# A change to a kernel

A Trainium2 kernel in raw Bass for eight cores. Each change is traced through the code before it is run; then its result is given, and at the end why.

## The inputs

From the reference program:

~~~python
D_MODEL = 1024
BATCH = 8
SEQ = 4096
DEPTH = 1
ATT_HEAD_DIM = 128
ATT_GROUPS = ((128, 1), (512, 4), (2048, 16))
ATT_N_GROUPS = 3
ATT_KV_HEADS = 4
ATT_Q_HEADS = ATT_N_GROUPS * ATT_KV_HEADS
ATT_Q_WIDTH = ATT_Q_HEADS * ATT_HEAD_DIM
ATT_KV_WIDTH = ATT_KV_HEADS * ATT_HEAD_DIM
ATT_BLOCK = 128
ROPE_THETA = 10000.0
M_HEADS = 4
M_HEAD_DIM = 256
M_WIDTH = M_HEADS * M_HEAD_DIM
M_CONV = 4
M_CHUNK = 128
IN_WIDTH = ATT_Q_WIDTH + 3 * ATT_KV_WIDTH + 3 * M_WIDTH + 2 * D_MODEL
LN_EPS = 1e-5
def setup_inputs(seed: int = 0) -> dict:
    key = jax.random.key(seed)
    ks = jax.random.split(key, 24)
    f32 = jnp.float32
    beta = (8.0 * DEPTH) ** -0.25
    def nrm(k, shape, scale):
        return jax.random.normal(k, shape, f32) * scale
    x = jax.random.normal(ks[0], (BATCH, SEQ, D_MODEL), f32)
    c = jax.random.normal(ks[1], (BATCH, D_MODEL), f32)
    offset = jax.random.randint(ks[2], (BATCH, 1), 0, 1024, dtype=jnp.int32)
    positions = (jnp.arange(SEQ, dtype=jnp.int32)[None, :] + offset).astype(jnp.int32)
    w_ada = nrm(ks[3], (DEPTH, D_MODEL, 3 * D_MODEL), D_MODEL ** -0.5)
    b_ada = nrm(ks[4], (DEPTH, 3 * D_MODEL), 0.02)
    w_in = nrm(ks[5], (DEPTH, D_MODEL, IN_WIDTH), D_MODEL ** -0.5)
    conv_w = nrm(ks[6], (DEPTH, M_CONV, M_WIDTH), M_CONV ** -0.5)
    conv_b = nrm(ks[7], (DEPTH, M_WIDTH), 0.02)
    w_qm = nrm(ks[8], (DEPTH, M_HEADS, M_HEAD_DIM, M_HEAD_DIM), M_HEAD_DIM ** -0.5)
    w_km = nrm(ks[9], (DEPTH, M_HEADS, M_HEAD_DIM, M_HEAD_DIM), M_HEAD_DIM ** -0.5)
    w_vm = nrm(ks[10], (DEPTH, M_HEADS, M_HEAD_DIM, M_HEAD_DIM), M_HEAD_DIM ** -0.5)
    w_if = nrm(ks[11], (DEPTH, 3 * M_WIDTH, 2 * M_HEADS), (3 * M_WIDTH) ** -0.5)
    b_i = nrm(ks[12], (DEPTH, M_HEADS), 0.1)
    b_f = 3.0 + nrm(ks[13], (DEPTH, M_HEADS), 0.5)
    b_if = jnp.concatenate([b_i, b_f], axis=-1)
    mh_norm_w = 1.0 + nrm(ks[14], (DEPTH, M_WIDTH), 0.02)
    skip_m = 1.0 + nrm(ks[15], (DEPTH, M_WIDTH), 0.02)
    w_pa = nrm(ks[16], (DEPTH, ATT_KV_WIDTH, D_MODEL), beta * ATT_KV_WIDTH ** -0.5)
    w_pm = nrm(ks[17], (DEPTH, M_WIDTH, D_MODEL), beta * M_WIDTH ** -0.5)
    w_out = nrm(ks[18], (DEPTH, D_MODEL, D_MODEL), beta * D_MODEL ** -0.5)
    ln_g = 1.0 + nrm(ks[19], (DEPTH, D_MODEL), 0.02)
    ln_b = nrm(ks[20], (DEPTH, D_MODEL), 0.02)
    return {'x': x, 'c': c, 'positions': positions, 'w_ada': w_ada, 'b_ada': b_ada,
            'w_in': w_in, 'conv_w': conv_w, 'conv_b': conv_b, 'w_qm': w_qm, 'w_km': w_km,
            'w_vm': w_vm, 'w_if': w_if, 'b_if': b_if, 'mh_norm_w': mh_norm_w, 'skip_m': skip_m,
            'w_pa': w_pa, 'w_pm': w_pm, 'w_out': w_out, 'ln_g': ln_g, 'ln_b': ln_b}
~~~

## The kernel

This version passes the check below. Parts that the changes do not touch are left out, as marked.

~~~python
import numpy as np
from contextlib import ExitStack
import concourse.bass as bass
import concourse.mybir as mybir
from concourse.bass_utils import run_bass_kernel_spmd
F32 = mybir.dt.float32
BF16 = mybir.dt.bfloat16
I32 = mybir.dt.int32
AF = mybir.ActivationFunctionType
ALU = mybir.AluOpType
AX = mybir.AxisListType
P = 128
D = 1024
BLK = 512
S_LEN = 4096
NBLK = S_LEN // BLK
NTILE = S_LEN // P
HALF = S_LEN // 2
# ... lines 19 to 29 left out
CK_XM0, CK_XM1, CK_ZM0, CK_ZM1, CK_ZA, CK_OM0, CK_OM1, \
    CK_GA0, CK_GA1, CK_GM0, CK_GM1, CK_PA, CK_PM0, CK_PM1, CK_OUT0, CK_OUT1 = range(16)
NCHUNK = 16
W_IN_COL = (6, 7, 8, 9, 5, 10, 11, 12, 13, 14, 15)
# ... lines 34 to 48 left out
        return [], [("GATE", q - 10)]
    return [("XM", 0, q - 2)] if q > 1 else [], []
def rope_due(n):
    return n - 2 if n > 33 or n < 32 and n % 16 > 1 else None
def chunk_fill(a, t):
# ... lines 54 to 60 stand in the diff
        for part in stage0_keys(a):
            names += part
    for st in range(NSTAGE):
        for q in range(12):
            for part in slot_keys(st, q):
                names += part
    order = [(key, "D" if key[0] in ("QK", "GATE") else "A") for key in names]
    for a in range(NBLK):
        if a:
# ... lines 70 to 77 stand in the diff
            order += [(key, "D" if key[0] == "OUT" else "A") for key in keys if key is not None]
        order += [(("PA", a, j), "D") for j in range(8)]
        if a + 1 < NBLK:
            order += [(("XM", a + 1, j), "A") for j in range(8)]
    order += [(("PM", NBLK - 1, j), "D") for j in range(8)]
    order += [(("OUT", NBLK - 1, c, t), "D") for c in range(2) for t in range(4)]
    pos, emptier, count = {}, [], []
    n = {"A": 0, "D": 0}
    for i, (key, eng) in enumerate(order):
# ... lines 87 to 92 left out
LAST_OF_CHUNK = {
    CK_ZA: lambda a: ("ZA", a, 3),
    CK_XM0: lambda a: ("XM", a, 3), CK_XM1: lambda a: ("XM", a, 7), CK_ZM0: lambda a: ("ZM", a, 3),
    CK_ZM1: lambda a: ("ZM", a, 7), CK_OM0: lambda a: ("OM", a, 0, 3), CK_OM1: lambda a: ("OM", a, 1, 3),
    CK_GA0: lambda a: ("GA", a, 3), CK_GA1: lambda a: ("GA", a, 7), CK_GM0: lambda a: ("GM", a, 3),
    CK_GM1: lambda a: ("GM", a, 7), CK_PA: lambda a: ("PA", a, 7), CK_PM0: lambda a: ("PM", a, 3),
    CK_PM1: lambda a: ("PM", a, 7), CK_OUT0: lambda a: ("OUT", a, 0, 3), CK_OUT1: lambda a: ("OUT", a, 1, 3),
}
def weight_order():
    seq = [(0, CK_XM0), (0, CK_XM1)]
    for a in range(NBLK):
        if a:
# ... lines 105 to 112 stand in the diff
W_SEQ = weight_order()
W_POS = {key: i for i, key in enumerate(W_SEQ)}
def w_buf(i):
    return i % 2
def att_tile(g, st, q, jj):
    h, half = divmod(st, 2)
    krow = 4 if h % 2 == 0 else 0
    grp, j4 = divmod(q, 4)
    kt, kt0 = g.QK[half][:, krow, :], g.QK[0][:, krow, :]
    if grp == 0:
        t = 4 * j4 + jj
        own, first, back = slice(t * P, (t + 1) * P), t == 0, slice(15 * P, 16 * P)
        both = slice((t - 1) * P, (t + 1) * P)
        vi, vprev = t, 15
    elif grp == 1:
        own, first, back = slice(j4 * BLK + jj, (j4 + 1) * BLK, 4), j4 == 0, slice(3 * BLK + jj, HALF, 4)
        both = slice((j4 - 1) * BLK + jj, (j4 + 1) * BLK, 4)
        vi, vprev = 16 + 4 * j4 + jj, 16 + 12 + jj
    else:
        c = 4 * j4 + jj
        own, first, back = slice(c, HALF, 16), True, slice(c, HALF, 16)
        both = None
        vi, vprev = 32 + c, 32 + c
    queries = g.QK[half][:, 1 + grp, own]
    v_own = g.Vr[st % 3][:, vi, :]
    if not first:
        step = 4 if grp == 1 else 1
        return queries, kt[:, own], v_own, kt[:, both], None, g.Vr[st % 3][:, vi - step, :]
    if half:
        return queries, kt[:, own], v_own, None, kt0[:, back], g.Vr[(st - 1) % 3][:, vprev, :]
    return queries, kt[:, own], v_own, None, None, None
def lacks_before(st, q, jj):
    grp, j4 = divmod(q, 4)
    return st % 2 == 0 and (grp == 2 or (grp == 1 and j4 == 0) or (grp == 0 and j4 == 0 and jj == 0))
class Names:
    pass
def build_nc():
# ... lines 150 to 152 left out
    def din(name, shape, dt=F32):
        return nc.dram_tensor(name, list(shape), dt, kind="ExternalInput").ap()
# ... lines 155 to 184 left out
    g.vd = nc.dram_tensor("vd", [4, S_LEN, 128], BF16).ap()
    g.hd = nc.dram_tensor("hd", [NBLK, P, 8, BLK], BF16).ap()
# ... lines 187 to 199 left out
    g.ident_b = sb("ident_b", [P, 128], BF16)
# ... lines 201 to 229 left out
    g.QK = [sb("QK%d" % i, [P, 5, HALF], BF16) for i in range(2)]
    after_QK = place["at"]
    v_at = place["at"]
    g.Vr = [sb("Vr%d" % i, [P, 48, 128], BF16) for i in range(3)]
# ... lines 234 to 245 left out
    qk_bytes = 5 * HALF * 2
# ... lines 247 to 251 left out
    g.vst = [g.QK[i][:, 0, :].rearrange("p (r c) -> p r c", r=4) for i in range(2)]
# ... lines 253 to 279 left out
    g.hT = sb("hT", [P, 8, BLK], BF16)
# ... lines 281 to 286 left out
    gmT = sb("gmT", [P, 8, BLK], BF16)
# ... lines 288 to 293 left out
    g.og = g.zs
    g.ogT = sb("ogT", [P, 4, BLK], BF16)
    g.yminT = sb("yminT", [P, 8, BLK], BF16)
# ... lines 297 to 300 left out
    g.xcT = sb("xcT", [P, 8, BLK], BF16)
    g.zmT = sb("zmT", [P, 8, BLK], BF16)
    g.om = sb("om", [P, 4, D], BF16)
    g.qkmT = [sb("qmT", [P, 8, BLK], BF16), sb("kmT", [P, 8, BLK], BF16)]
# ... lines 305 to 321 left out
    g.gT = [sb("gaT", [P, 8, BLK], BF16), gmT]
    g.mT = sb("mT", [P, 8, BLK], BF16)
    g.xr = [sb("xr%d" % i, [P, D], F32) for i in range(4)]
# ... lines 325 to 328 left out
    with ExitStack() as st:
        def sem(name):
            return st.enter_context(nc.semaphore(name))
        g.b012 = st.enter_context(nc.psum_tensor("b012", [P, 1536], F32))
        g.b3 = st.enter_context(nc.psum_tensor("b3", [P, 512], F32))
        g.pj = [st.enter_context(nc.psum_tensor("pj%d" % i, [P, 512], F32)) for i in range(2)]
        g.tA = st.enter_context(nc.psum_tensor("tA", [P, 1024], BF16))
        g.tB = st.enter_context(nc.psum_tensor("tB", [P, 1024], BF16))
        s.const = [sem("d_const%d" % i) for i in range(14)]
# ... lines 338 to 342 left out
        s.wst = [sem("d_wst%d" % i) for i in range(2)]
        s.wqk = [sem("d_wqk%d" % i) for i in range(4)]
        s.wv = sem("d_wv")
        s.xt = [sem("d_xt%d" % i) for i in range(XT_RING)]
# ... lines 347 to 352 stand in the diff
        s.xr = [sem("d_xr%d" % i) for i in range(4)]
        s.y = [sem("d_y%d" % i) for i in range(4)]
        s.ada = sem("pe_ada")
        s.gsl = sem("pe_gate_slice")
# ... lines 357 to 361 left out
        s.pv = sem("pe_pv")
        s.ogt = sem("pe_ogt")
# ... lines 364 to 372 left out
        s.apj = sem("act_pj")
# ... lines 374 to 378 left out
        s.ogc = sem("act_ogc")
# ... lines 380 to 392 left out
        s.sma = sem("dve_masked")
# ... lines 394 to 399 left out
        s.dh = sem("dve_h")
# ... lines 401 to 403 left out
        s.dfin = sem("dve_final")
# ... lines 405 to 430 left out
def tensor_program(e, g, s):
    def room(key):
        i = POS[key] - 2
        if i >= 0:
            e.wait_ge(s.apj if EMPTIER[i] == "A" else s.dpj, COUNT[i])
        return ring_bank(g, key)
    def weights(a, ck):
        i = W_POS[(a, ck)]
        e.wait_ge(s.wst[w_buf(i)], 16 * (i // 2 + 1))
        return g.wst[w_buf(i)]
    def project(key, w, c0, lhs_tokens=None):
        ps = room(key)
        for k in range(8):
            if lhs_tokens is None:
                m = e.matmul(ps, w[:, k, c0:c0 + 128], g.hT[:, k, :], start=k == 0, stop=k == 7)
            else:
                m = e.matmul(ps, g.hT[:, k, lhs_tokens], w[:, k, :], start=k == 0, stop=k == 7)
        m.then_inc(s.pj)
# ... lines 449 to 456 left out
    def v_tile(a, r):
        if r == 0:
            e.wait_ge(s.apj, COUNT[POS[("X", a, 7)]])
# ... lines 460 to 462 left out
        for k in range(8):
            m = e.matmul(ps, g.hT_all[:, k, a * BLK + r:(a + 1) * BLK:4], g.wst[1][:, k, :], start=k == 0, stop=k == 7)
        m.then_inc(s.pj)
    def rope_transposes(n):
# ... lines 467 to 469 left out
        for i in range(4):
            m = e.transpose(g.tB[:, n % 2 * 512 + i * 128:n % 2 * 512 + (i + 1) * 128],
                            g.qr[n % 3][:, i * 128:(i + 1) * 128], g.ident_b[:])
        m.then_inc(s.tq)
    def qk_tile(n):
        h, t = divmod(n, 32)
# ... lines 476 to 498 left out
    def fold(mi):
# ... lines 500 to 503 left out
        for j in range(8):
            h, dc = divmod(j, 2)
# ... lines 506 to 510 left out
    def fill(keys):
        for key in keys:
            if key[0] == "X":
                x_tile(key[1], key[2])
            elif key[0] == "V":
                v_tile(key[1], key[2])
            elif key[0] == "QK":
                qk_tile(key[1])
            elif key[0] == "GATE":
                gate_tile(key[1])
            else:
                if key[2] == 0:
                    e.wait_ge(s.hT, 16)
                project(key, weights(0, CK_XM0 + key[2] // 4), key[2] % 4 * 128)
    e.wait_ge(s.asilu, 1)
    for k in range(8):
# ... lines 527 to 531 left out
        m.then_inc(s.ada)
# ... lines 533 to 535 left out
    m.then_inc(s.ada)
# ... lines 537 to 548 left out
    m.then_inc(s.ada)
    rope_transposes(14)
    rope_transposes(15)
    def scores(G):
        st, q = divmod(G, 12)
# ... lines 554 to 557 left out
        for jj in range(4):
            pr = 2 * G + jj // 2
            if jj % 2 == 0 and pr > 2:
                e.wait_ge(s.sma, 2 * (pr - 2))
# ... lines 562 to 571 left out
    def p_transposes(G):
        st, q = divmod(G, 12)
        e.wait_ge(s.ex, 4 * G + 4)
        e.wait_ge(s.pc, G)
        for jj in range(4):
            for part in range(2):
                if part == 0 and lacks_before(st, q, jj):
                    continue
                m = e.transpose(g.tA[:, (4 * part + jj) * 128:(4 * part + jj + 1) * 128],
                                g.Pb[G % 2][:, jj, part * 128:(part + 1) * 128], g.ident_b[:])
        m.then_inc(s.tp)
# ... lines 583 to 589 stand in the diff
            _, _, v_own, _, _, v_before = att_tile(g, st, q, jj)
            out = g.b3[:, jj * 128:(jj + 1) * 128]
            if v_before is not None:
                e.matmul(out, g.PT[G % 2][:, jj, :], v_before, start=True, stop=False)
            m = e.matmul(out, g.PT[G % 2][:, 4 + jj, :], v_own, start=v_before is None, stop=True)
        m.then_inc(s.pv)
    scores(0)
    for G in range(NQUAD):
# ... lines 598 to 609 stand in the diff
            rope_transposes(30)
            rope_transposes(31)
    values(NQUAD - 1)
    e.wait_ge(s.oe, NQUAD)
    def chunk_tiles(name, ck, a, first):
        w = weights(a, ck)
        for jj in range(4):
            project((name, a, first + jj), w, jj * 128)
    def pm_tiles(a):
        e.wait_ge(s.em, 16 * (a + 1))
        for c in range(2):
            w = weights(a, CK_PM0 + c)
# ... lines 622 to 626 left out
    def out_half(key, part):
# ... lines 628 to 630 left out
        w = weights(a, CK_OUT0 + c)
# ... lines 632 to 636 left out
    def gate_half(key, part):
        name, a, j = key
        w = weights(a, (CK_GA0 if name == "GA" else CK_GM0) + j // 4)
# ... lines 640 to 644 left out
    def fill_half(key, part):
        if key is None:
            return
        if key[0] == "OUT":
# ... lines 649 to 651 left out
    def qkm_tiles(a, lo, hi):
        for i in range(lo, hi):
            h, ec, m_ = i // 4, i // 2 % 2, i % 2
            ps = room(("QKM", a, i))
            wb = g.wk_b if m_ else g.wq_b
# ... lines 657 to 662 stand in the diff
        else:
            e.wait_ge(s.cst, 32 * a)
        for c in range(4):
            for j in range(8):
# ... lines 667 to 678 left out
    def chunk_inputs(a, t):
# ... lines 680 to 699 left out
        if t == 0:
            e.wait_ge(s.apj, COUNT[POS[("QKM", a, 15)]])
# ... lines 702 to 708 left out
    def state(a, t, h):
        ci = 4 * a + t
        tb = t % 2
        if h == 0:
            e.wait_ge(s.apj, COUNT[POS[("KM", a, t, 1)]])
# ... lines 714 to 723 left out
    def sums(a, t, h):
# ... lines 725 to 730 left out
        if n > 1:
            e.wait_ge(s.dh, 4 * (n - 1))
# ... lines 733 to 737 left out
    def chunk_steps(a, t):
        f = chunk_fill(a, t)
        for h in range(4):
            fill_half(f[2 + h // 2], h % 2)
            state(a, t, h)
# ... lines 743 to 759 stand in the diff
        for j in range(8):
            ps = room(("PA", a, j))
            for k in range(4):
                m = e.matmul(ps, w[:, k, j * 128:(j + 1) * 128], g.ogT[:, k, :], start=k == 0, stop=k == 3)
            m.then_inc(s.pj)
    def hidden_transposes(a, p):
# ... lines 766 to 769 left out
        for jj in range(2):
            for t in range(4):
                j = 2 * p + jj
                m = e.transpose(g.tA[:, jj * 512 + t * 128:jj * 512 + (t + 1) * 128],
                                g.hn[:, t, j * 128:(j + 1) * 128], g.ident_b[:])
        m.then_inc(s.ht)
    def xm_tiles(a, lo, hi):
        if lo == 0:
            e.wait_ge(s.hT, 16 * (a + 1))
        for j in range(lo, hi):
            project(("XM", a, j), weights(a, CK_XM0 + j // 4), j % 4 * 128)
    for i in range(3):
        e.wait_ge(s.wsmall[i], 16)
    for a in range(NBLK):
        if a:
            pm_tiles(a - 1)
        chunk_tiles("ZM", CK_ZM0, a, 0)
        chunk_tiles("ZM", CK_ZM1, a, 4)
# ... lines 788 to 799 stand in the diff
                e.wait_ge(s.dg, 17 * a + 2)
                e.transpose(g.b3[0:16, 128:256], g.gv4[:], g.ident_f).then_inc(s.gt)
            if i == 5:
                e.wait_ge(s.dg, 17 * a + 4)
                e.matmul(g.b3[:, 64:80], g.ones_f[0:16, :], g.mx16[0:16, 16:32], start=True, stop=True).then_inc(s.gt)
# ... lines 805 to 812 stand in the diff
            if a + 1 < NBLK:
                xm_tiles(a + 1, 2 * p, 2 * p + 2)
    pm_tiles(NBLK - 1)
    for c in range(2):
        for t in range(4):
            for part in range(2):
                out_half(("OUT", NBLK - 1, c, t), part)
def scalar_program(e, g, s):
    def full(key):
        e.wait_ge(s.pj, POS[key] + 1)
        return ring_bank(g, key)
# ... lines 824 to 830 left out
    def qk_copy(n):
        h, t = divmod(n, 32)
# ... lines 833 to 835 left out
        if n == 32:
            for i in range(4):
                e.wait_ge(s.vst[i], 16 * NBLK)
        e.wait_ge(s.tq, n + 1)
        e.copy(g.QK[t // 16][:, row:row + 4, t % 16 * P:(t % 16 + 1) * P],
               g.tB[:, n % 2 * 512:n % 2 * 512 + 512].rearrange("p (r j) -> p r j", r=4)).then_inc(s.cq)
    def xm_copy(a, j):
        if a and j == 0:
            e.wait_ge(s.halo_out, 8 * a)
        e.copy(g.xmT[:, j, 3:515], full(("XM", a, j))).then_inc(s.apj)
    def fill(keys):
        for key in keys:
            if key[0] == "X":
# ... lines 849 to 851 left out
                e.activation(g.hT_all[:, k, a * BLK:(a + 1) * BLK], full(key), AF.Identity,
                             bias=g.sh[:, k:k + 1], scale=g.sc1[:, k:k + 1]).then_inc(s.apj)
            elif key[0] == "V":
                _, a, r = key
                if r == 0 and a > 1:
                    for h in range(4):
                        e.wait_ge(s.vst[h], 16 * (a - 1))
                e.copy(g.vst[a % 2][:, r, :], full(key)).then_inc(s.apj)
            elif key[0] == "QK":
                if rope_due(key[1]) is not None:
                    qk_copy(rope_due(key[1]))
            elif key[0] == "XM":
                xm_copy(0, key[2])
        if keys and keys[-1][0] == "V" and keys[-1][2] == 3 and keys[-1][1] + 1 < NBLK:
            x_norm(keys[-1][1] + 1)
    e.wait_ge(s.const[3], 16)
    e.activation(g.siluc[:], g.cTs[:], AF.Silu).then_inc(s.asilu)
    for c in range(4):
        for i, dst in enumerate((g.sinT, g.cosT)):
            e.wait_ge(s.dang, 12 * c + 6 * (i + 1))
            e.activation(dst[:, 8 * c:8 * c + 8, :], g.angQ[:], AF.Sin).then_inc(s.trig)
    e.wait_ge(s.pset, 3)
    x_norm(0)
    for a in range(4):
        for part in stage0_keys(a):
            fill(part)
    qk_copy(14)
# ... lines 879 to 888 stand in the diff
    def p_copy(G):
        st, q = divmod(G, 12)
        lo = sum(lacks_before(st, q, jj) for jj in range(4))
        e.wait_ge(s.tp, G + 1)
        if G > 1:
            e.wait_ge(s.pv, G - 1)
        e.copy(g.PT[G % 2][:, lo:8, :], g.tA[:, lo * 128:1024].rearrange("p (t j) -> p t j", j=128)).then_inc(s.pc)
    def o_copy(G):
        e.wait_ge(s.pv, G + 1)
        e.copy(g.Ot[G % 4][:, :, 0:128], g.b3[:].rearrange("p (t j) -> p t j", j=128)).then_inc(s.oe)
# ... lines 899 to 912 stand in the diff
            qk_copy(30)
            qk_copy(31)
    o_copy(NQUAD - 1)
    def conv_silu(a, j):
        if a and j == 0:
            e.wait_ge(s.ae, 8 * a)
        e.wait_ge(s.cv, 32 * a + 4 * j + 4)
        e.activation(g.xcT[:, j, :], g.cacc[j % 2][:], AF.Silu, bias=g.convb[:, j:j + 1]).then_inc(s.axc)
    def zm_silu(a, j):
        if a and j == 0:
            e.wait_ge(s.em, 16 * a)
        e.activation(g.zmT[:, j, :], full(("ZM", a, j)), AF.Silu).then_inc(s.apj)
    def qkm_copy(a, i):
        if a and i == 0:
            e.wait_ge(s.num, 16 * a)
        h, ec, m_ = i // 4, i // 2 % 2, i % 2
        ps = full(("QKM", a, i))
        if m_ == 0:
# ... lines 931 to 936 stand in the diff
        name, a, j = key
        if a and j == 0:
            last = ("PA" if name == "GA" else "PM", a - 1, 7)
            e.wait_ge(s.dpj, COUNT[POS[last]])
        e.activation(g.gT[0 if name == "GA" else 1][:, j, :], full(key), AF.Sigmoid).then_inc(s.apj)
    def chunk_inputs(a, t):
# ... lines 943 to 949 left out
        for hp in range(2):
            ps = full(("VM", a, t, hp))
# ... lines 952 to 955 left out
            m.then_inc(s.apj)
            fill_out(f[hp])
        for hp in range(2):
            e.mul(g.kt[tb][:, hp * 512:(hp + 1) * 512], full(("KM", a, t, hp)), 1.0 / 16.0).then_inc(s.apj)
# ... lines 960 to 980 left out
            e.wait_ge(s.axc, 8 * (a + 1))
        if j > 1:
            e.wait_ge(s.em, 16 * a + 2 * (j - 2) + 1)
        e.activation(g.cacc[j % 2][:], g.xcT[:, j, :], AF.Identity, scale=g.skipc[:, j:j + 1]).then_inc(s.ae)
# ... lines 985 to 998 stand in the diff
        e.wait_ge(s.ga, 3 * a + 1)
# ... lines 1000 to 1012 stand in the diff
        for t in range(4):
            f = chunk_fill(a, t)
            chunk_inputs(a, t)
            state_scaled(a, t, 0)
            state_scaled(a, t, 1)
            fill_out(f[2])
            state_scaled(a, t, 2)
            state_scaled(a, t, 3)
            fill_out(f[3])
            if t:
# ... lines 1023 to 1037 stand in the diff
        for p in range(4):
            if a + 1 < NBLK:
                xm_copy(a + 1, 2 * p)
                xm_copy(a + 1, 2 * p + 1)
            if p < 3:
                skip_term(a, 2 * p + 2)
                skip_term(a, 2 * p + 3)
def vector_program(e, g, s):
    def full(key):
        e.wait_ge(s.pj, POS[key] + 1)
        return ring_bank(g, key)
# ... lines 1049 to 1061 left out
    def rope(n):
        t = n % 32
        ps = full(("QK", n))
# ... lines 1065 to 1073 left out
        e.tensor_tensor(t2v[:, :, 1, :], psv[:, :, 0, :], sb1, ALU.mult).then_inc(s.dpj)
        if n > 2:
            e.wait_ge(s.tq, n - 2)
        e.wait_ge(s.rp, 2 * n + 2)
        e.wait_ge(s.dpj, COUNT[POS[("QK", n)]])
        e.tensor_tensor(g.qr[n % 3][:], g.t1[:], g.t2[:], ALU.add).then_inc(s.rq)
    def gate_row(i):
        ps = full(("GATE", i))
        e.tensor_tensor(g.gate_bc[:, i * 512:(i + 1) * 512], ps, g.gate_bc[:, i * 512:(i + 1) * 512],
                        ALU.add).then_inc(s.dpj)
    def fill(keys):
        for key in keys:
            if key[0] == "QK":
                rope(key[1])
            elif key[0] == "GATE":
                gate_row(key[1])
        if keys and keys[-1][0] == "V" and keys[-1][2] == 3 and keys[-1][1] + 1 < NBLK:
            x_stats(keys[-1][1] + 1)
    e.wait_ge(s.const[0], 16)
    e.tensor_copy(g.ident_b[:], g.ident_f).then_inc(s.dset)
    e.tensor_copy(g.triU_b[:], g.tri_f).then_inc(s.dset)
    e.wait_ge(s.const[2], 16)
    e.tensor_copy(g.pos_f[:], g.pos_i[:]).then_inc(s.dset)
    e.wait_ge(s.const[1], 16)
    e.wait_ge(s.dset, 3)
    for c in range(4):
# ... lines 1100 to 1103 left out
        for i in range(2):
            src = g.angT if i == 0 else g.angT2
# ... lines 1106 to 1111 left out
            e.tensor_scalar(g.angQ[:], src[:], INV2PI, None, ALU.mult).then_inc(s.dang)
# ... lines 1113 to 1117 left out
            e.scalar_tensor_tensor(g.angQ[:], g.angQ[:], -TWO_PI, src[:], ALU.mult, ALU.add).then_inc(s.dang)
# ... lines 1119 to 1121 left out
    e.wait_ge(s.ada, 8)
    for piece in range(4):
        src = g.b012[0:1, piece * 512:(piece + 1) * 512] if piece < 3 else g.b3[0:1, :]
        e.tensor_copy(g.adarow[0:1, piece * 512:(piece + 1) * 512], src).then_inc(s.arow)
    e.wait_ge(s.const[4], 16)
    e.wait_ge(s.ada, 9)
# ... lines 1128 to 1142 left out
    e.wait_ge(s.ada, 10)
# ... lines 1144 to 1151 left out
    def masked(G):
        st, q = divmod(G, 12)
# ... lines 1154 to 1157 left out
        for jj in range(4):
# ... lines 1159 to 1163 left out
            e.tensor_tensor_reduce(g.sm[G % 2][:, jj, lo:256], g.b012[:, c0 + lo:c0 + 256], g.mask[:, lo:256],
                                   -(128.0 ** -0.5), 3.0e38, ALU.add, ALU.min,
                                   g.Ot[G % 4][:, jj, 128:129]).then_inc(s.sma)
    e.wait_ge(s.const[13], 16)
# ... lines 1168 to 1170 left out
    for G in range(NQUAD):
        before, after = slot_keys(G // 12, G % 12)
        if G + 1 < NQUAD:
            masked(G + 1)
        fill(before)
        fill(after)
        if G == 84:
            e.wait_ge(s.pv, 72)
            for k in range(8):
                e.tensor_scalar(g.sbc[:, k, :], g.ones_f, g.gatec[:, k:k + 1], None, ALU.mult).then_inc(s.dset2)
            e.wait_ge(s.const[12], 16)
    def conv(a, j):
        ca = g.cacc[j % 2]
        n = 32 * a + 4 * j
        if j == 0:
            e.wait_ge(s.halo_in, a + 1)
            if a == 0:
                e.wait_ge(s.const[7], 16)
            else:
                e.wait_ge(s.em, 16 * a)
        e.wait_ge(s.apj, COUNT[POS[("XM", a, j)]])
# ... lines 1192 to 1198 left out
    def pm_out(a, j):
        ps = full(("PM", a, j))
# ... lines 1201 to 1207 left out
    def out_rows(key):
        _, a, c, t = key
        i = 4 * c + t
        ps = full(("OUT", a, c, t))
        if i < 2:
            e.wait_ge(s.mt, 8 * (a + 1))
        else:
            e.wait_ge(s.dfin, 28 * a + i - 1)
# ... lines 1216 to 1218 left out
        e.wait_ge(s.xr[t], 16 * (a + 1))
        e.wait_ge(s.dpj, COUNT[POS[("OUT", a, c, t)]])
        xh = g.xr[t][:, c * 512:(c + 1) * 512]
        e.scalar_tensor_tensor(xh, xh, ALPHA, g.u1[i % 2][:], ALU.mult, ALU.add).then_inc(s.dfin)
    def out_stats(a):
        n = 28 * a
        e.wait_ge(s.dfin, n + 8)
        if a:
            e.wait_ge(s.prs3, 2 * a)
        for t in range(4):
            for hf in range(2):
                e.bn_stats(g.bn3[:, t, hf, :], g.xr[t][:, hf * 512:(hf + 1) * 512]).then_inc(s.dfin)
            e.wait_ge(s.dfin, n + 8 + 3 * t + 2)
            e.bn_aggr(g.mv3[:, t, :], g.bn3[:, t].rearrange("p a b -> p (a b)")).then_inc(s.dfin)
    def out_final(a, t):
        n = 28 * a + 20 + 2 * t
        if t == 0:
            e.wait_ge(s.prs3, 2 * (a + 1))
            if a == 0:
                e.wait_ge(s.const[10], 16)
                e.wait_ge(s.const[11], 16)
        e.wait_ge(s.dfin, n)
        e.scalar_tensor_tensor(g.xr[t][:], g.xr[t][:], g.mv3[:, t, 0:1], g.lng_bc[:], ALU.subtract,
                               ALU.mult).then_inc(s.dfin)
        e.wait_ge(s.dfin, n + 1)
        e.scalar_tensor_tensor(g.xr[t][:], g.xr[t][:], g.rs3[:, t:t + 1], g.lnb_bc[:], ALU.mult,
                               ALU.add).then_inc(s.dfin)
# ... lines 1246 to 1273 left out
    def hidden(a, t, h):
# ... lines 1275 to 1277 left out
        if h == 0:
            if t == 0:
                e.wait_ge(s.apj, COUNT[POS[("OM", a, 1, 3)]])
            if ci > 1:
                e.wait_ge(s.ah, 4 * (ci - 1))
            if ci:
                e.wait_ge(s.dh, 16 * ci)
# ... lines 1285 to 1287 left out
        e.tensor_scalar(dc[:, 4 + h:5 + h], ps[:, 256:257], -1.0, None, ALU.mult).then_inc(s.dh)
        e.wait_ge(s.dh, n + 1)
        e.scalar_tensor_tensor(dc[:, h:h + 1], ps[:, 256:257], dc[:, 4 + h:5 + h],
                               g.gx4[:, 32 + 4 * t + h:33 + 4 * t + h], ALU.max, ALU.max).then_inc(s.dh)
        e.wait_ge(s.dh, n + 2)
        e.reciprocal(dc[:, 8 + h:9 + h], dc[:, h:h + 1]).then_inc(s.dh)
        e.wait_ge(s.dh, n + 3)
        e.scalar_tensor_tensor(g.hg[tb][:, h * 256:(h + 1) * 256], ps[:, 0:256], dc[:, 8 + h:9 + h],
                               g.om[:, t, h * 256:(h + 1) * 256], ALU.mult, ALU.mult).then_inc(s.dh)
    def hidden_stats(a, t):
# ... lines 1298 to 1304 left out
        for h in range(4):
            e.wait_ge(s.dh, 4 * (4 * ci + h + 1))
# ... lines 1307 to 1310 left out
    def fill_out(key):
        if key is not None and key[0] == "OUT":
            out_rows(key)
    def hidden_out(a, j):
# ... lines 1315 to 1320 left out
        elif a:
            e.wait_ge(s.dfin, 28 * a - 20)
        e.scalar_tensor_tensor(g.u1[j % 2][:], g.tA[:, j % 2 * 512:(j % 2 + 1) * 512], g.mhw[:, j:j + 1],
# ... lines 1324 to 1326 left out
    for a in range(NBLK):
# ... lines 1328 to 1333 left out
        if a:
            e.wait_ge(s.dh, 64 * a)
# ... lines 1336 to 1398 left out
        e.wait_ge(s.apj, COUNT[POS[("ZA", a, 3)]])
        if a:
            e.wait_ge(s.ogt, 2 * a)
        e.tensor_tensor(g.og[:].rearrange("p r (h d) -> p h r d", h=4),
                        g.MO[:, 0:16, 0:128].rearrange("p (h r) d -> p h r d", h=4),
                        g.zs[:].rearrange("p r (h d) -> p h r d", h=4), ALU.mult).then_inc(s.fin)
        for t in range(4):
# ... lines 1406 to 1409 left out
            score_mask(a, t)
            state(a, t, 0)
            state(a, t, 1)
            fill_out(f[2])
# ... lines 1414 to 1419 stand in the diff
            hidden(a, t, 2)
            hidden(a, t, 3)
            fill_out(f[5])
# ... lines 1423 to 1436 stand in the diff
    for j in range(8):
        pm_out(a, j)
    for c in range(2):
        for t in range(4):
            out_rows(("OUT", a, c, t))
    out_stats(a)
    for t in range(4):
        out_final(a, t)
def gpsimd_program(e, g, s):
# ... lines 1446 to 1449 left out
    e.dma_start(out=g.mask[:], in_=g.mg12_d[:, 0:256]).then_inc(s.const[13], 16)
# ... lines 1451 to 1459 left out
    def cast(ck):
        if ck <= CK_GM1:
            src, k = g.w_in[:, W_IN_COL[ck] * 512:(W_IN_COL[ck] + 1) * 512], 8
        elif ck == CK_PA:
            src, k = g.w_pa, 4
        elif ck in (CK_PM0, CK_PM1):
            c = ck - CK_PM0
            src, k = g.w_pm[:, c * 512:(c + 1) * 512], 8
        else:
            c = ck - CK_OUT0
# ... lines 1470 to 1480 stand in the diff
        if G in (15, 20, 25, 30):
            e.wait_ge(s.pv, G)
            if G == 15:
                e.wait_ge(s.pj, POS[("QK", 31)] + 1)
            head_weights(2, [G // 5 - 3])
        if G in (40, 45, 50, 55):
            e.wait_ge(s.pv, G)
# ... lines 1488 to 1491 left out
    for i, (dst, src) in enumerate(((g.wq_b, g.w_qm), (g.wk_b, g.w_km), (g.wv_b, g.w_vm))):
        e.dma_start(out=dst[:], in_=src.rearrange("h (c p) e -> p h c e", p=P)).then_inc(s.wsmall[i], 16)
# ... lines 1494 to 1497 left out
    def halo(a):
# ... lines 1499 to 1503 left out
        for j in range(8):
            e.wait_ge(s.apj, COUNT[POS[("XM", a, j)]])
            e.tensor_copy(g.halo[:, j, 0:3], g.xmT[:, j, 512:515]).then_inc(s.halo_out)
    def out_rstd(a):
        e.wait_ge(s.dfin, 28 * a + 20)
# ... lines 1509 to 1531 left out
    for a in range(NBLK):
# ... lines 1533 to 1536 left out
        if a + 1 < NBLK:
            halo(a + 1)
    out_rstd(NBLK - 1)
def sync_program(e, g, s):
# ... lines 1541 to 1543 left out
    late = [(g.lng_bc[:], g.ln_g[0:1, :].partition_broadcast(P)),
            (g.lnb_bc[:], g.ln_b[0:1, :].partition_broadcast(P)),
            (g.gate_bc[:], g.b_ada[0:1, 2 * D:3 * D].partition_broadcast(P))]
    def ada_slice(k):
        if k > 3:
            e.wait_ge(s.ada, k - 3)
# ... lines 1550 to 1561 left out
    def rows(a, t):
        return slice(a * BLK + t * P, a * BLK + (t + 1) * P)
# ... lines 1564 to 1567 left out
    def h_store(a):
        e.wait_ge(s.apj, COUNT[POS[("X", a, 7)]])
        e.dma_start(out=g.hd[a], in_=g.hT_all[:, :, a * BLK:(a + 1) * BLK]).then_inc(s.hst[a], 16)
    def v_store(a):
        e.wait_ge(s.apj, COUNT[POS[("V", a, 3)]])
        for h in range(4):
            e.dma_start(out=g.vd[h, a * BLK:(a + 1) * BLK, :].rearrange("(i r) d -> i r d", r=4),
                        in_=g.vst[a % 2][:, :, h * 128:(h + 1) * 128]).then_inc(s.vst[h], 16)
    def v_load(st, grp):
        h, half = divmod(st, 2)
        src = g.vd[h, half * HALF:(half + 1) * HALF, :]
# ... lines 1579 to 1586 stand in the diff
                        in_=src.rearrange("(n i r) d -> i n (r d)", n=4, r=4)).then_inc(s.vl[1], 16)
        else:
            e.dma_start(out=dst[:, 32:48, :].rearrange("p c d -> p (c d)"),
                        in_=src.rearrange("(i c) d -> i (c d)", c=16)).then_inc(s.vl[2], 16)
    def load_weights(i):
        a, ck = W_SEQ[i]
        if a == 0:
            e.wait_ge(s.cast[ck], 16)
        if i > 1:
            b, before = W_SEQ[i - 2]
            e.wait_ge(s.pj, POS[LAST_OF_CHUNK[before](b)] + 1)
        e.dma_start(out=g.wst[w_buf(i)][:].rearrange("p k n -> p (k n)"), in_=g.wbf[ck]).then_inc(s.wst[w_buf(i)], 16)
# ... lines 1599 to 1603 left out
    def o_store(G):
        st, q = divmod(G, 12)
        h, half = divmod(st, 2)
        grp, j4 = divmod(q, 4)
        e.wait_ge(s.oe, G + 1)
        src = g.Ot[G % 4][:]
        out = g.od[grp, h, half * HALF:(half + 1) * HALF, :]
        if grp == 0:
            out = out[j4 * BLK:(j4 + 1) * BLK, :].rearrange("(t p) c -> p t c", p=P)
        elif grp == 1:
            out = out[j4 * BLK:(j4 + 1) * BLK, :].rearrange("(i r) c -> i r c", r=4)
        else:
            out = out.rearrange("(i c) e -> i c e", c=16)[:, 4 * j4:4 * j4 + 4, :]
        e.dma_start(out=out, in_=src).then_inc(s.od[G % 4], 16)
    for i, (dst, src) in enumerate(consts[:5]):
        e.dma_start(out=dst, in_=src).then_inc(s.const[i], 16)
# ... lines 1620 to 1629 left out
    e.wait_ge(s.ada, 8)
    e.dma_start(out=g.wif_s[:], in_=g.w_if.rearrange("(c p) g -> p c g", p=P)).then_inc(s.wifT[0], 16)
    for i, (dst, src) in enumerate(consts[5:]):
        e.dma_start(out=dst, in_=src).then_inc(s.const[5 + i], 16)
# ... lines 1634 to 1642 left out
    for grp in range(3):
        v_load(0, grp)
    for G in range(NQUAD):
        st, q = divmod(G, 12)
        if st == 0:
# ... lines 1648 to 1650 left out
                    x_load(T)
                h_store(a)
            if q % 3 == 1:
                v_store(a)
            if q == 11:
# ... lines 1656 to 1670 stand in the diff
            e.wait_ge(s.dpj, COUNT[POS[("PM", a - 1, 7)]])
        for i in range(3):
# ... lines 1673 to 1703 stand in the diff
    i = np.arange(128)[:, None]
    p = np.arange(128)[None, :]
    mg0 = np.zeros((128, 4, 5, 128), np.float32)
    for r in range(4):
# ... lines 1708 to 1723 left out
    invf = np.broadcast_to(invf[None, :], (128, 64)).copy()
# ... lines 1725 to 1768 left out
~~~

## The check

Each version is built for the chip and then run in the instruction-level simulator with its race detector on. The run must end, and the outputs must be finite and agree with the reference within bounds. A version can fail by a data race, a semaphore race, a deadlock, NaN or inf, wrong values, a read of memory that it has not written, or a refusal by the build. The simulator fills memory that was never written with NaN and refuses most reads of bytes that still belong to an earlier tile.

## Change 1, to the kernel above

~~~diff
--- before.py
+++ after.py
@@ -54,7 +54,8 @@
     gates = [("GA", a, j) for j in range(8)] + [("GM", a, j) for j in range(8)]
     if a == 0:
         return [None, None] + gates[4 * t:4 * t + 4]
-    return ([("OUT", a - 1, c, r) for c in range(2) for r in range(4)] + gates)[6 * t:6 * t + 6]
+    rows = [("OUT", a - 1, c, r) for c in range(2) for r in range(4)]
+    return (rows[:4] + gates[:4] + rows[4:] + gates[4:])[6 * t:6 * t + 6]
 def ring_table():
     names = []
     for a in range(4):
@@ -70,8 +71,11 @@
             order += [(("PM", a - 1, j), "D") for j in range(8)]
         order += [(("ZM", a, j), "A") for j in range(8)]
         order += [(("ZA", a, r), "A") for r in range(4)]
+        order += [(("OM", a, 0, t), "A") for t in range(2)]
         for i in range(8):
-            order += [(("QKM", a, 2 * i), "A"), (("QKM", a, 2 * i + 1), "A"), (("OM", a, i // 4, i % 4), "A")]
+            order += [(("QKM", a, 2 * i), "A"), (("QKM", a, 2 * i + 1), "A")]
+            if i < 6:
+                order += [(("OM", a, (i + 2) // 4, (i + 2) % 4), "A")]
         for t in range(4):
             f = chunk_fill(a, t)
             keys = [("VM", a, t, 0), f[0], ("VM", a, t, 1), f[1], ("KM", a, t, 0), ("KM", a, t, 1)] + f[2:]
@@ -105,8 +109,10 @@
             seq += [(a - 1, CK_PM0), (a - 1, CK_PM1)]
         seq += [(a, ck) for ck in (CK_ZM0, CK_ZM1, CK_ZA, CK_OM0, CK_OM1)]
         if a:
-            seq += [(a - 1, CK_OUT0), (a - 1, CK_OUT1)]
-        seq += [(a, ck) for ck in (CK_GA0, CK_GA1, CK_GM0, CK_GM1, CK_PA)]
+            seq += [(a - 1, CK_OUT0), (a, CK_GA0), (a - 1, CK_OUT1)]
+        else:
+            seq += [(a, CK_GA0)]
+        seq += [(a, ck) for ck in (CK_GA1, CK_GM0, CK_GM1, CK_PA)]
         if a + 1 < NBLK:
             seq += [(a + 1, CK_XM0), (a + 1, CK_XM1)]
     return seq + [(NBLK - 1, ck) for ck in (CK_PM0, CK_PM1, CK_OUT0, CK_OUT1)]
@@ -347,6 +353,7 @@
         s.hst = [sem("d_h_store%d" % i) for i in range(NBLK)]
         s.vst = [sem("d_v_store%d" % i) for i in range(4)]
         s.vl = [sem("d_v_load%d" % i) for i in range(3)]
+        s.vlp = [sem("d_v_load_pool%d" % i) for i in range(3)]
         s.od = [sem("d_o_store%d" % i) for i in range(4)]
         s.mo = [sem("d_o_load%d" % i) for i in range(3)]
         s.hT = sem("d_hT")
@@ -583,7 +590,10 @@
     def values(G):
         st, q = divmod(G, 12)
         if q % 4 == 0:
-            e.wait_ge(s.vl[q // 4], 16 * (st + 1))
+            if st < 2:
+                e.wait_ge(s.vl[q // 4], 16 * (st + 1))
+            else:
+                e.wait_ge(s.vlp[q // 4], 16 * (st - 1))
         e.wait_ge(s.pc, G + 1)
         e.wait_ge(s.oe, G)
         for jj in range(4):
@@ -598,12 +608,12 @@
         before, after = slot_keys(G // 12, G % 12)
         if G + 1 < NQUAD:
             scores(G + 1)
-        if G:
-            values(G - 1)
         if G == 84:
             rope_transposes(126)
             rope_transposes(127)
         fill(before)
+        if G:
+            values(G - 1)
         p_transposes(G)
         fill(after)
         if G == 10:
@@ -657,6 +667,8 @@
             for dc in range(2):
                 m = e.matmul(ps, wb[:, h, dc, ec * 128:(ec + 1) * 128], g.xcT[:, 2 * h + dc, :], start=dc == 0, stop=dc == 1)
             m.then_inc(s.pj)
+    def om_tile(a, i):
+        project(("OM", a, i // 4, i % 4), weights(a, CK_OM0 + i // 4), 0, slice(i % 4 * P, (i % 4 + 1) * P))
     def gate_sums(a):
         if a == 0:
             e.wait_ge(s.dset2, 4)
@@ -743,17 +755,16 @@
         for h in range(4):
             fill_half(f[4 + h // 2], h % 2)
             sums(a, t, h)
-    def og_transposes(a):
+    def og_transposes(a, half):
         e.wait_ge(s.fin, 14 * (a + 1))
         if a:
             e.wait_ge(s.em, 16 * a)
-        for half in range(2):
-            if half:
-                e.wait_ge(s.ogc, 2 * a + 1)
-            for i in range(8):
-                m = e.transpose(g.tA[:, i * 128:(i + 1) * 128],
-                                g.og[:, 2 * half + i // 4, i % 4 * 128:(i % 4 + 1) * 128], g.ident_b[:])
-            m.then_inc(s.ogt)
+        if half:
+            e.wait_ge(s.ogc, 2 * a + 1)
+        for i in range(8):
+            m = e.transpose(g.tA[:, i * 128:(i + 1) * 128],
+                            g.og[:, 2 * half + i // 4, i % 4 * 128:(i % 4 + 1) * 128], g.ident_b[:])
+        m.then_inc(s.ogt)
     def pa_tiles(a):
         w = weights(a, CK_PA)[:].rearrange("p k n -> p (k n)").rearrange("p (k n) -> p k n", k=4)
         e.wait_ge(s.ogc, 2 * (a + 1))
@@ -788,12 +799,14 @@
         w = weights(a, CK_ZA)
         for r in range(4):
             project(("ZA", a, r), w, 0, slice(r, BLK, 4))
+        om_tile(a, 0)
+        om_tile(a, 1)
         e.wait_ge(s.axc, 8 * (a + 1))
         gate_sums(a)
         for i in range(8):
             qkm_tiles(a, 2 * i, 2 * i + 2)
-            w = weights(a, CK_OM0 + i // 4)
-            project(("OM", a, i // 4, i % 4), w, 0, slice(i % 4 * P, (i % 4 + 1) * P))
+            if i < 6:
+                om_tile(a, i + 2)
             if i == 1:
                 gate_prefix(a)
             if i == 3:
@@ -805,8 +818,8 @@
         for t in range(4):
             chunk_inputs(a, t)
             chunk_steps(a, t)
-            if t == 1:
-                og_transposes(a)
+            if t in (1, 2):
+                og_transposes(a, t - 1)
         pa_tiles(a)
         for p in range(4):
             hidden_transposes(a, p)
@@ -879,10 +892,10 @@
     qk_copy(15)
     def exp(G):
         st, q = divmod(G, 12)
-        e.wait_ge(s.sma, 4 * G + 4)
         if G > 1:
             e.wait_ge(s.tp, G - 1)
         for jj in range(4):
+            e.wait_ge(s.sma, 4 * G + jj + 1)
             lo = 128 if lacks_before(st, q, jj) else 0
             e.activation(g.Pb[G % 2][:, jj, lo:256], g.sm[G % 2][:, jj, lo:256], AF.Exp, scale=-1.0,
                          bias=g.Ot[G % 4][:, jj, 128:129], accum_out=g.Ot[G % 4][:, jj, 129:130]).then_inc(s.ex)
@@ -899,14 +912,14 @@
     exp(0)
     for G in range(NQUAD):
         before, after = slot_keys(G // 12, G % 12)
-        if G:
-            o_copy(G - 1)
         if G + 1 < NQUAD:
             exp(G + 1)
         if G == 84:
             qk_copy(126)
             qk_copy(127)
         fill(before)
+        if G:
+            o_copy(G - 1)
         p_copy(G)
         fill(after)
         if G == 10:
@@ -931,6 +944,9 @@
             e.copy(g.qkmT[0][:, 2 * h + ec, :], ps).then_inc(s.apj)
         else:
             e.mul(g.qkmT[1][:, 2 * h + ec, :], ps, 1.0 / 16.0).then_inc(s.apj)
+    def om_sigmoid(a, i):
+        c, t = divmod(i, 4)
+        e.activation(g.om[:, t, c * 512:(c + 1) * 512], full(("OM", a, c, t)), AF.Sigmoid).then_inc(s.apj)
     def fill_out(key):
         if key is None or key[0] == "OUT":
             return
@@ -985,14 +1001,19 @@
     for a in range(NBLK):
         for j in range(8):
             zm_silu(a, j)
-            if j in (0, 1, 3, 4, 6, 7):
-                conv_silu(a, (0, 1, 0, 2, 3, 0, 4, 5)[j])
+            if j in (1, 2, 4, 5, 7):
+                conv_silu(a, (0, 0, 1, 0, 2, 3, 0, 4)[j])
         if a:
             e.wait_ge(s.ogt, 2 * a)
         for r in range(4):
             e.activation(g.zs[:, r, :], full(("ZA", a, r)), AF.Silu).then_inc(s.apj)
-            if r % 2:
-                conv_silu(a, 6 + r // 2)
+            if r in (0, 2):
+                conv_silu(a, 5 + r // 2)
+        conv_silu(a, 7)
+        if a:
+            e.wait_ge(s.dh, 64 * a)
+        om_sigmoid(a, 0)
+        om_sigmoid(a, 1)
         g4 = g.gsb4[:].rearrange("p (c g) -> p c g", g=8)
         e.wait_ge(s.dg, 17 * a + 1)
         e.activation(g.ge4[:].rearrange("p (c h) -> p c h", h=4), g4[:, :, 4:8], AF.Exp, scale=-1.0).then_inc(s.ga)
@@ -1000,13 +1021,11 @@
         e.activation(g.gn4[:], g.ge4[:], AF.Ln, bias=g.one_col).then_inc(s.ga)
         e.wait_ge(s.fin, 14 * a + 3)
         e.activation(g.mgE[:], g.mgE[:], AF.Exp).then_inc(s.mge)
-        if a:
-            e.wait_ge(s.dh, 64 * a)
         for i in range(8):
             qkm_copy(a, 2 * i)
             qkm_copy(a, 2 * i + 1)
-            e.activation(g.om[:, i % 4, i // 4 * 512:(i // 4 + 1) * 512], full(("OM", a, i // 4, i % 4)),
-                         AF.Sigmoid).then_inc(s.apj)
+            if i < 6:
+                om_sigmoid(a, i + 2)
         e.wait_ge(s.dg, 17 * a + 17)
         e.activation(g.gx4[:], g.gx4[:], AF.Exp).then_inc(s.ga)
         e.wait_ge(s.ga, 3 * a + 3)
@@ -1023,15 +1042,15 @@
                 hidden_norm(a, t - 1)
             fill_out(f[4])
             fill_out(f[5])
-            if t == 1:
-                if a:
+            if t in (1, 2):
+                half = t - 1
+                if a and half == 0:
                     e.wait_ge(s.pj, POS[("PA", a - 1, 7)] + 1)
-                for half in range(2):
-                    e.wait_ge(s.ogt, 2 * a + half + 1)
-                    for r in range(2):
-                        m = e.copy(g.ogT[:, :, 2 * half + r:BLK:4],
-                                   g.tA[:, r * 512:(r + 1) * 512].rearrange("p (h j) -> p h j", h=4))
-                    m.then_inc(s.ogc)
+                e.wait_ge(s.ogt, 2 * a + half + 1)
+                for r in range(2):
+                    m = e.copy(g.ogT[:, :, 2 * half + r:BLK:4],
+                               g.tA[:, r * 512:(r + 1) * 512].rearrange("p (h j) -> p h j", h=4))
+                m.then_inc(s.ogc)
         skip_term(a, 0)
         skip_term(a, 1)
         hidden_norm(a, 3)
@@ -1414,6 +1433,8 @@
             state(a, t, 2)
             state(a, t, 3)
             fill_out(f[3])
+            if a and t == 3:
+                out_final(a - 1, 2)
             hidden(a, t, 0)
             hidden(a, t, 1)
             fill_out(f[4])
@@ -1423,14 +1444,16 @@
             hidden_stats(a, t)
             if a and t == 1:
                 out_stats(a - 1)
-            if a and t > 1:
-                out_final(a - 1, 2 * t - 4)
-                out_final(a - 1, 2 * t - 3)
+            if a and t == 2:
+                out_final(a - 1, 0)
+                out_final(a - 1, 1)
         for j in range(8):
             ps = full(("PA", a, j))
             if j == 0:
                 e.wait_ge(s.apj, COUNT[POS[("GA", a, 7)]])
             e.tensor_tensor(g.mT[:, j, :], ps, g.gT[0][:, j, :], ALU.mult).then_inc(s.dpj)
+        if a:
+            out_final(a - 1, 3)
         for j in range(8):
             hidden_out(a, j)
     a = NBLK - 1
@@ -1470,11 +1493,29 @@
             src, k = g.w_out[:, c * 512:(c + 1) * 512], 8
         e.dma_start(out=g.wbf[ck].rearrange("p (k n) -> p k n", k=k),
                     in_=src.rearrange("(k p) n -> p k n", p=P)).then_inc(s.cast[ck], 16)
+    e.wait_ge(s.ada, 5)
     e.dma_start(out=g.wst[1][:], in_=g.w_in[:, 2048:2560].rearrange("(k p) n -> p k n", p=P)).then_inc(s.wv, 16)
     head_weights(0, range(4))
     e.wait_ge(s.pj, POS[("V", 7, 3)] + 1)
     head_weights(1, range(4))
+    def v_load(st, grp):
+        h, half = divmod(st, 2)
+        src = g.vd[h, half * HALF:(half + 1) * HALF, :]
+        dst = g.Vr[st % 3]
+        if grp == 0:
+            e.dma_start(out=dst[:, 0:16, :], in_=src.rearrange("(t p) d -> p t d", p=P)).then_inc(s.vlp[0], 16)
+        elif grp == 1:
+            e.dma_start(out=dst[:, 16:32, :].rearrange("p (n r) d -> p n (r d)", n=4),
+                        in_=src.rearrange("(n i r) d -> i n (r d)", n=4, r=4)).then_inc(s.vlp[1], 16)
+        else:
+            e.dma_start(out=dst[:, 32:48, :].rearrange("p c d -> p (c d)"),
+                        in_=src.rearrange("(i c) d -> i (c d)", c=16)).then_inc(s.vlp[2], 16)
+    for h in range(4):
+        e.wait_ge(s.vst[h], 16 * NBLK)
     for G in range(12, 88):
+        if G < 84 and G % 4 == 1:
+            e.wait_ge(s.pv, G)
+            v_load(G // 12 + 1, G % 12 // 4)
         if G % 5 == 2:
             e.wait_ge(s.pv, G)
             cast(G // 5 - 2)
@@ -1579,8 +1620,6 @@
         dst = g.Vr[st % 3]
         if grp == 0:
             e.wait_ge(s.vst[h], 16 * (4 if st == 0 else 8))
-            if st > 1:
-                e.wait_ge(s.pv, 12 * (st - 1))
             e.dma_start(out=dst[:, 0:16, :], in_=src.rearrange("(t p) d -> p t d", p=P)).then_inc(s.vl[0], 16)
         elif grp == 1:
             e.dma_start(out=dst[:, 16:32, :].rearrange("p (n r) d -> p n (r d)", n=4),
@@ -1656,15 +1695,19 @@
                 e.wait_ge(s.pj, POS[("X", 7, 7)] + 1)
                 for grp in range(3):
                     v_load(1, grp)
-        elif st < 7 and q in (1, 4, 7):
-            v_load(st + 1, q // 3)
         if G == 84:
             e.wait_ge(s.pj, POS[("QK", 127)] + 1)
             h_load(0)
             load_weights(0)
+        if G == 86:
             load_weights(1)
-            for i, (dst, src) in enumerate(late):
-                e.dma_start(out=dst, in_=src).then_inc(s.const[10 + i], 16)
+        if 87 <= G < 90:
+            dst, src = late[89 - G]
+            e.dma_start(out=dst, in_=src).then_inc(s.const[99 - G], 16)
+        if G == 93:
+            load_weights(2)
+        if G == 95:
+            load_weights(3)
         o_store(G)
     def o_load(a):
         if a:
@@ -1673,31 +1716,40 @@
             e.dma_start(out=g.MO[:, 16 * i:16 * i + 16, :].rearrange("p (h r) e -> p h (r e)", h=4),
                         in_=g.od[i, :, a * BLK:(a + 1) * BLK, :].rearrange("h (i r) e -> i h (r e)", r=4)
                         ).then_inc(s.mo[i], 16)
-    def x_load_again(a):
-        for t in range(4):
-            if a:
-                e.wait_ge(s.y[t], 16 * a)
-            e.dma_start(out=g.xr[t][:], in_=g.x[rows(a, t), :]).then_inc(s.xr[t], 16)
-    def y_store(a):
-        for t in range(4):
-            e.wait_ge(s.dfin, 28 * a + 20 + 2 * t + 2)
-            e.dma_start(out=g.y[rows(a, t), :], in_=g.xr[t][:]).then_inc(s.y[t], 16)
+    def x_load_again(a, t):
+        if a:
+            e.wait_ge(s.y[t], 16 * a)
+        e.dma_start(out=g.xr[t][:], in_=g.x[rows(a, t), :]).then_inc(s.xr[t], 16)
+    def y_store(a, t):
+        e.wait_ge(s.dfin, 28 * a + 20 + 2 * t + 2)
+        e.dma_start(out=g.y[rows(a, t), :], in_=g.xr[t][:]).then_inc(s.y[t], 16)
     for i in range(4):
         e.wait_ge(s.od[i], 16 * (NQUAD // 4))
     for i, (a, ck) in enumerate(W_SEQ):
-        if i > 1:
+        if i > 3:
             load_weights(i)
-        if i == 1 or ck == CK_ZM1 and a:
+        if i == 1 or ck == CK_ZA and a:
             o_load(a)
         if ck == CK_PA and a + 1 < NBLK:
             h_load(a + 1)
-        if ck == CK_XM1 and a > 1:
-            y_store(a - 2)
-        if ck == CK_PM1:
-            if a == NBLK - 1:
-                y_store(a - 1)
-            x_load_again(a)
-    y_store(NBLK - 1)
+        if ck == CK_PA and a:
+            y_store(a - 1, 0)
+        if ck in (CK_XM0, CK_XM1) and a > 1:
+            y_store(a - 2, 1 if ck == CK_XM0 else 2)
+        if ck == CK_PM0 and a:
+            y_store(a - 1, 3)
+        if ck == CK_ZM1 and a:
+            x_load_again(a - 1, 0)
+        if ck == CK_OM0 and a:
+            x_load_again(a - 1, 1)
+        if ck == CK_OM1 and a:
+            x_load_again(a - 1, 2)
+            x_load_again(a - 1, 3)
+        if ck == CK_PM1 and a == NBLK - 1:
+            for t in range(4):
+                x_load_again(a, t)
+    for t in range(4):
+        y_store(NBLK - 1, t)
     for t in range(4):
         e.wait_ge(s.y[t], 16 * NBLK)
 def _consts():
~~~

### Trace

1. The hunks in diff order.
- `chunk_fill`, `ring_table`, `weight_order`: OUT rows are interleaved with gates, OM 0 and 1 go ahead of QKM, and GA0 goes between OUT0 and OUT1. This touches `POS`, `COUNT`, `W_SEQ` and the banks `pj`.
- New semaphores `s.vlp[0..2]`; `values` waits on them for st >= 2.
- PE loop: `fill(before)` now precedes `values(G - 1)`. ACT loop: `fill(before)` precedes `o_copy(G - 1)`.
- `om_tile`, `om_sigmoid`: same operands, earlier place. `og_transposes` and the `ogT` copies: one half at t == 1, the other at t == 2.
- `exp`: the `sma` wait becomes one per jj. Conv and silu calls are re-spaced.
- DVE tail: `out_final` calls are spread out.
- Pool: a wait `s.ada >= 5`, waits on `s.vst`, and `v_load` for stages 2 to 7.
- Sync: those loads are gone; `load_weights(1)` moves to G == 86, the `late` loads to G 87 to 89, chunks 2 and 3 to G 93 and 95; `x_load_again` and `y_store` are split per t.

2. V loads on Pool. For G % 4 == 1 the code waits `s.pv >= G` and then loads stage `G // 12 + 1`, group `G % 12 // 4`. First trips: G = 13, 17, 21 load stage 2, groups 0, 1, 2 into `Vr[2]`. A middle trip: G = 49 loads stage 5, group 0 into `Vr[2]`. The last: G = 81 loads stage 7, group 2. Does G = 49 overwrite V tiles still to be read? `Vr[2]` held stage 2, read by stage 2 and, through `g.Vr[(st - 1) % 3]`, by stage 3. Stage 3 ends at values(47), and pv >= 49 covers values(48). This closes.

3. Counts of `vlp`. Stage 2 waits 16 * (2 - 1) = 16, stage 7 waits 80; five loads come before stage 7's own, hence six in all and a total of 96. Stage 7 is the sixth loaded stage: st - 1 = 6, so its wait is 16 * 6 = 96, not 80; the figure just given for it is corrected. Could a later load fill the count early? Group 0's next load after G = 13 is at G = 25, behind pv >= 25, which needs values(24), and PE had waited `vlp[0] >= 16` before it. Groups 1 and 2 behave alike: values(28) before G = 29, values(32) before G = 33. The Trainium skill's DMA page warns that two DMAs in flight on one semaphore make an intermediate count meaningless; here only one is ever in flight per semaphore. This closes. Pool's reads of `g.vd` follow `wait_ge(s.vst[h], 16 * NBLK)` for all four h, which is the full count of eight stores each.

4. `s.ada >= 5` on Pool before the load of `wst[1]`. PE's `s.ada` increments wait on `s.asilu`, which ACT gives after `const[3]`, a sync load. No printed step on that path waits on this Pool DMA. The setup from 1446 to 1449 is left out but lies earlier on the Pool queue. Nothing printed fails here.

5. PE and ACT reorder. In trip G, PE runs scores(G+1), fill(before), values(G-1), p_transposes(G). ACT runs exp(G+1), fill(before), o_copy(G-1), p_copy(G). values(G-1) needs pc >= G, from p_copy(G-1) in ACT's trip G-1, and oe >= G-1, from o_copy(G-2) in the same earlier trip. ACT's fill needs `pj` from PE's fill, which precedes values. exp(G+1) needs tp >= G, from p_transposes(G-1). All arrows point backwards. No cycle in the printed lines.

6. `exp` waits `s.sma >= 4 * G + jj + 1`. `masked` increments `s.sma` once per jj in the same order, on the instruction that writes `g.sm[G % 2][:, jj, ...]` and the bias column. Each activation reads only its own jj, so the wait matches.

7. The `late` loads. The list has `lng_bc` at 0, `lnb_bc` at 1, `gate_bc` at 2. `dst, src = late[89 - G]` with `s.const[99 - G]` gives G = 87: `gate_bc` on const[12]; G = 88: `lnb_bc` on const[11]; G = 89: `lng_bc` on const[10]. The pairing is as before. Who waits? `out_final(0, 0)` waits for const[10] and const[11], much later. const[12] is waited for in the DVE loop, which no hunk alters:
`if G == 84:` ... `e.wait_ge(s.const[12], 16)`.

8. Question: can sync reach G = 87 while DVE stands in trip 84? DVE's trip 84 has run `masked(85)` and the fills, then `sbc`, then stops on const[12]. `masked(86)` is issued in trip 85, behind that wait on the same in-order queue.
Sync ends each trip with `o_store(G)`, whose line is `e.wait_ge(s.oe, G + 1)`. To begin trip 87 it must pass `o_store(86)`, that is oe >= 87.
The 87th `oe` increment is o_copy(86), which waits `s.pv >= 87`, so values(86). That waits `s.pc >= 87`, so p_copy(86), which waits `s.tp >= 87`, so p_transposes(86). That waits `s.ex >= 4 * 86 + 4 = 348`, so all of exp(86). Its first activation waits `s.sma >= 345`.
After masked(85), `s.sma` is 4 * 86 = 344. The 345th increment belongs to masked(86).

9. Is there another source for const[12]? Printed increments are `consts[:5]` on 0 to 4, `consts[5:]` from 5 up, `late` on 10 to 12, and the mask on 13. The length of `consts` is left out, but `late` starting at 10 in the passing code places it at ten entries, 5 to 9 for the second part. So only the load at G == 87 can meet the wait. Before the change it was issued at G == 84 ahead of `o_store(84)`. There sync had only to pass `o_store(83)`, needing oe >= 84 and hence masked(83), which DVE issues in trip 82. The cycle is new: DVE waits for sync's G = 87 load, sync for oe 87, ACT for sma 345, DVE.

10. Remaining places. `load_weights(1)` at G 86 would come after `o_store(85)`, needing masked(85), which is done; its first use is XM 4 in stage 7, later than the stop. Chunks 2 and 3 at G 93 and 95, the OM order, the `og` halves, the split `x_load_again` and `out_final` all lie beyond G = 87 and are not reached. Apart from the Pool `v_load`, a plain bf16 copy from DRAM to SBUF, no new operand has a form or memory that the printed lines did not already use on that engine.

11. Weighing. Steps 2 to 6 show no earlier fault up to stage 7. The cycle of step 8 depends on no timing: every schedule stops with DVE on const[12] and sync on oe >= 87. The forecast is a deadlock near G = 84 to 86.

Verdict before the run: it deadlocks (chance of passing: 2 in 100).

### Result

The version deadlocked.

~~~text
DeadlockException: Deadlock detected!
simulate(): machine quiescent with 5 timeline(s) still parked — deadlock:
  Core 0: DVE waits for SP, SP waits for ACT, ACT waits for DVE.
  Core 0: DVE is stuck at I-20816 (EventSemaphore, just after kernel.py:1199): d_const12 (Sem112) is 0 and must be >= 16. SP I-27185 (DMACopy, kernel.py:1706) would add 16, but comes 8 instructions after I-27177, where SP is stuck.
  Core 0: SP is stuck at I-27177 (EventSemaphore, just before kernel.py:1656): act_o_copied (Sem212) is 84 and must be >= 85. ACT I-16210 (TensorCopy, kernel.py:911) would add 1, but comes 9 instructions after I-16201, where ACT is stuck; 11 more instructions would add to it.
  Core 0: ACT is stuck at I-16201 (EventSemaphore, just before kernel.py:900): dve_masked (Sem228) is 344 and must be >= 345. DVE I-28012 (ISA, kernel.py:1183) would add 1, but comes 5 instructions after I-20816, where DVE is stuck; 39 more instructions would add to it.
  Core 0: PE is stuck at I-5068 (EventSemaphore, just before kernel.py:572): dve_masked (Sem228) is 344 and must be >= 346. DVE I-28012 (ISA, kernel.py:1183) would add 1, but comes 5 instructions after I-20816, where DVE is stuck; 39 more instructions would add to it.
  Core 0: PL is stuck at I-26310 (EventSemaphore, just before kernel.py:1494): pe_pv (Sem197) is 85 and must be >= 87. PE I-5091 (Matmult, kernel.py:604) would add 1, but comes 23 instructions after I-5068, where PE is stuck; 10 more instructions would add to it.
~~~

## Trying a fix

Step 8 found it. DVE waits for `s.const[12]`, due at G == 87; SP already stops in `o_store(84)`, as `o_copy(84)` follows `exp(86)`, which needs sma 345. With DVE's wait left in trip 84, the load must precede `o_store(84)`. Separately, `y_store(6, 1)` and `y_store(6, 2)` are never issued: no XM chunk of block 8 exists.

~~~diff
--- before.py
+++ after.py
@@ -1700,7 +1700,9 @@
             h_load(0)
             load_weights(0)
+            dst, src = late[2]
+            e.dma_start(out=dst, in_=src).then_inc(s.const[12], 16)
         if G == 86:
             load_weights(1)
-        if 87 <= G < 90:
+        if 88 <= G < 90:
             dst, src = late[89 - G]
             e.dma_start(out=dst, in_=src).then_inc(s.const[99 - G], 16)
@@ -1738,4 +1740,7 @@
             y_store(a - 2, 1 if ck == CK_XM0 else 2)
         if ck == CK_PM0 and a:
+            if a == NBLK - 1:
+                y_store(a - 1, 1)
+                y_store(a - 1, 2)
             y_store(a - 1, 3)
         if ck == CK_ZM1 and a:
~~~

SP reached `o_store(84)` in the failed run, so a `gate_bc` load ahead of it is issued and frees DVE; that is its old trip. The two added stores bring `s.y[1]` and `s.y[2]` to 112, which `x_load_again(7, t)` needs, and finally to 128. The tail has not yet run: the earlier OM writes and the split `og` halves on `tA` rest partly on left-out lines. That is the main risk. Chance of passing: 80 in 100.

The patched version passed the check.

The run confirms that the version with both hunks ends with accepted values; it was not run on a chip. It tested neither hunk alone. The patch cures the stop: the `gate_bc` load goes back to trip 84, ahead of `o_store(84)`, and block 6 gets its two missing stores. It gives up one of the three later `late` loads; the rest of the change stays. The stores could also stand at `CK_PM1`, before `x_load_again`. The forecast's main risk, earlier OM writes and split `og` halves, did not show as a fault.

## Why change 1 failed

The deciding rule comes from the code and the message: each queue runs in order, so an instruction behind an unmet wait cannot supply that wait, even through other engines. Before the change the `gate_bc` load stood ahead of `o_store(84)`.

The second fault is one of counting. A store issued two blocks late, at an XM chunk, needs a chunk of that later block, and `W_SEQ` has none for block 8. In the failing version `s.y[1]` and `s.y[2]` would end at 16 * 6 = 96. Sync would stop in `x_load_again(7, 1)`, had the first deadlock not hidden it.

The same waits on a chip would never be met, so a chip would hang too (not run).

The trace in hindsight. The forecast was right and the cause is the real one; step 8 decided it. Some links in the trace are loose or false.

Step 8 asks for "oe >= 87" before trip 87. That is necessary, but sync already stops in `o_store(84)` at 85. Step 9's "sync for oe 87" and step 11's "sync on oe >= 87" are therefore false as places of the stop. Step 9's account of the order before the change falls short as well: `o_copy(83)` stood behind `exp(84)`, so `o_store(83)` needed `masked(84)`, issued in trip 83, and not only `masked(83)`. Its conclusion holds, since trip 83 comes before the wait on `s.const[12]`.

One sentence of step 10 is false in what it implies: "`load_weights(1)` at G 86 would come after `o_store(85)`, needing masked(85), which is done". `o_store(85)` needs oe 86, so `o_copy(85)`, which follows `exp(87)` and so needs `masked(87)`; G = 86 is not reached either. Step 10 is right that the split `x_load_again` is not reached, but no step counted the split stores, so the missing stores of block 6 were not found before the try. No run of the failing version reached them; they follow from the printed lines.

Step 9's count of ten `consts` was an inference; the message, naming SP I-27185 as the source for `d_const12`, supports it. Step 3 corrected its own 80 to 96. The patched version leaves `load_weights(1)` at G == 86, and the run shows that this place is reached once the ring is broken.

To carry over. When a DMA is issued later on a queue that each trip waits for compute, find every wait on its semaphore and check that no engine needed to reach the new issue point stops at one before it has done its part. Count the trip with the reordered loops of the same change, not the old ones. When stores are split over later blocks, count them at the last block too.
